# A change to a kernel

A Trainium2 kernel in raw Bass. Each change is traced through the code before it is run; then its result is given, and at the end why.

## The inputs

From the reference program:

~~~python
D_MODEL = 1024
BATCH = 1
SEQ = 1024
DEPTH = 2
CHUNK = 64
HEAD_DIM = 64
MIX_WIDTH = D_MODEL
H_A = 4
BAND_A = 9
REL_CLIP = 128
H_B = 4
KV_B = 2
WINDOW_B = 128
BAND_B = WINDOW_B // CHUNK
H_C = 4
DQK_C = HEAD_DIM // 2
DV_C = HEAD_DIM
H_D = 4
H_IDX = 4
D_IDX = 32
TOPK_MAX = 256
Q_BLOCK = 128
D_FF = 4 * D_MODEL
ROPE_THETA = 10000.0
LN_EPS = 1e-5
DEEPNORM_ALPHA = (2 * DEPTH) ** 0.25
DEEPNORM_BETA = (8 * DEPTH) ** -0.25
IN_SIZES = (
    H_A * HEAD_DIM, H_A * HEAD_DIM, H_A * HEAD_DIM,
    H_B * HEAD_DIM, KV_B * HEAD_DIM, KV_B * HEAD_DIM,
    H_C * 2 * DQK_C, H_C * 2 * DQK_C, H_C * DV_C,
    H_D * HEAD_DIM, HEAD_DIM, HEAD_DIM,
    H_IDX * D_IDX, D_IDX, H_IDX,
)
P_IN = sum(IN_SIZES)
kernel_name = "hybrid_chunk_causal_headgroups"
_drawn_inputs = setup_inputs
def setup_inputs(seed: int = 0) -> dict:
    key = jax.random.key(seed)
    ks = jax.random.split(key, 11)
    f32 = jnp.float32
    return {
        "x": jax.random.normal(ks[0], (BATCH, SEQ, D_MODEL), f32),
        "w_in": jax.random.normal(ks[1], (DEPTH, D_MODEL, P_IN), f32) * D_MODEL ** -0.5,
        "rel_bias": jax.random.normal(ks[2], (DEPTH, H_A, 2 * REL_CLIP + 1), f32) * 0.1,
        "sinks": jax.random.normal(ks[3], (DEPTH, H_B), f32) * 0.5,
        "diff_lambda": jax.random.normal(ks[4], (DEPTH, 4, DQK_C), f32) * 0.1,
        "diff_subln_g": 1.0 + 0.02 * jax.random.normal(ks[5], (DEPTH, DV_C), f32),
        "w_out": jax.random.normal(ks[6], (DEPTH, MIX_WIDTH, D_MODEL), f32) * (MIX_WIDTH ** -0.5 * DEEPNORM_BETA),
        "ln_g": 1.0 + 0.02 * jax.random.normal(ks[7], (DEPTH, 2, D_MODEL), f32),
        "ln_b": 0.02 * jax.random.normal(ks[8], (DEPTH, 2, D_MODEL), f32),
        "w_up": jax.random.normal(ks[9], (DEPTH, D_MODEL, D_FF), f32) * D_MODEL ** -0.5,
        "w_down": jax.random.normal(ks[10], (DEPTH, D_FF, D_MODEL), f32) * (D_FF ** -0.5 * DEEPNORM_BETA),
    }
def setup_inputs(seed=0):
    import zlib
    import numpy as np
    out = dict(_drawn_inputs(seed))
    spreads = {}
    factors = {'rel_bias': 32.944, 'sinks': 8.0, 'diff_lambda': 6.775, 'diff_subln_g': 8.0}
    for name, (base, spread) in spreads.items():
        noise = np.random.default_rng([zlib.crc32(name.encode()), seed]).standard_normal(out[name].shape)
        drawn = base * np.exp(spread * noise) if base else spread * noise
        out[name] = __import__('jax').numpy.asarray(drawn.astype(out[name].dtype))
    for name, factor in factors.items():
        out[name] = (out[name] * factor).astype(out[name].dtype)
    return out
~~~

## The kernel

This version passes the check below. Parts that the changes do not touch are left out, as marked.

~~~python
from contextlib import ExitStack
import numpy as np
import concourse.bass as bass
from concourse import mybir
F32 = mybir.dt.float32
F32R = mybir.dt.float32r
BF16 = mybir.dt.bfloat16
I32 = mybir.dt.int32
U8 = mybir.dt.uint8
ALU = mybir.AluOpType
ACT = mybir.ActivationFunctionType
AX_X = mybir.AxisListType.X
D_MODEL, SEQ, DEPTH, CHUNK, HD = 1024, 1024, 2, 64, 64
P = 128
TILES = SEQ // P
KT = D_MODEL // P
H = 4
D_FF = 4 * D_MODEL
BAND_A, REL_CLIP = 9, 128
TOPK = 256
H_IDX, D_IDX = 4, 32
DQK_C = 32
LN_EPS = 1e-5
ALPHA = (2 * DEPTH) ** 0.25
BIG = 1e30
W = 512
BLK = 256
A_Q, A_K, A_V = 0, 256, 512
B_Q, B_K, B_V = 768, 1024, 1152
C_Q, C_K, C_V = 1280, 1536, 1792
D_Q, D_K, D_V = 2048, 2304, 2368
I_Q, P_IN = 2432, 2596
N_ABC, N_D, N_I = D_Q, I_Q - D_Q, P_IN - I_Q
GROUPS = [(I_Q, P_IN), (D_Q, I_Q)] + [(W * j, W * j + W) for j in (2, 3, 1, 0)]
RING = 4
RAW_RING = 3
BAND_T = 5
A_W = BAND_T * P
B_W = 2 * P
FF_CHUNKS = D_FF // W
FIRST_SEL = TOPK // P
SEL = list(range(FIRST_SEL, TILES))
SEL_N = [P * (i + 1) for i in SEL]
SEL_AT = [sum(SEL_N[:j]) for j in range(len(SEL))]
NSEL = len(SEL)
BY_DVE, BY_ACT = [4, 3, 1], [5, 2, 0]
COL = {j: c for c, j in enumerate(BY_DVE + BY_ACT)}
TAKE_AFTER = {10: 2, 23: 3}
SLAB_OUT = KT * len(GROUPS)
SLAB_UP0 = SLAB_OUT + 2 * 2 * KT
LAST = FF_CHUNKS - 1
N_SLABS = SLAB_UP0 + 2 * KT + 2 * KT * LAST + 2 * KT
def slab_up(c):
    return SLAB_UP0 if c == 0 else SLAB_UP0 + 2 * KT * c
def hidden_place(n):
    c, b = divmod(n, 8)
    half, f = divmod(b, 4) if c == 0 else (b % 2, b // 2)
    return c, f, half
def down_place(n):
    c, b = divmod(n, 16)
    if c < LAST:
        return c, b // 8, b % 8, b % 8
    half, col, t = b // 8, b // 4 % 2, b % 4
    return c, col, 4 * half + t, 4 * col + t
def slab_down(c):
    return SLAB_UP0 + 2 * KT * (c + 1) + (KT if c < LAST else 0)
def turn_bank(n):
    return 2 * (n % 4) + 1 if n >= 40 else n % 4
# ... lines 69 to 81 left out
def _plan_releases():
    used, out, sums = 0, [], {}
    for start, n, name, tail in sorted(slab_runs()):
        assert start == len(out)
        for _ in range(n - len(tail)):
            used += 1
            out.append(("w_used", used))
        for events in tail:
            sums[name] = sums.get(name, 0) + events
            out.append((name, sums[name]))
    assert len(out) == N_SLABS
    return out
RELEASE = _plan_releases()
HEADS = [(kind, h) for kind in "CABD" for h in range(H)]
UNITS = [(hd, i) for hd in range(len(HEADS)) for i in range(TILES)]
S_OF = []
for _hd, _i in UNITS:
    _n = 1 + (S_OF[-1][-1] if S_OF else -1)
    S_OF.append([_n, _n + 1] if HEADS[_hd][0] == "C" else [_n])
UNIT_OF = [u for u, ss in enumerate(S_OF) for _ in ss]
N_UNITS, N_S = len(UNITS), len(UNIT_OF)
PB = 5
C_UNITS = H * TILES
STACK_DMAS = {"C": 12, "A": 5, "B": 5, "D": 5}
STACK_SLAB = SLAB_OUT + RING
def stacked_count(hd):
    return 16 * sum(STACK_DMAS[HEADS[g][0]] for g in range(hd % 2, hd + 1, 2))
def key_tiles(kind, i):
    return range({"A": max(0, i - BAND_T + 1), "B": max(0, i - 1), "C": 0, "D": 0}[kind], i + 1)
def tile_groups(kind, i):
    t = list(key_tiles(kind, i))
    return [t[j:j + 4] for j in range(0, len(t), 4)]
TURNS = []
QK_TURN, P_TURN, P_SLOT = {}, {}, {}
def _plan_turns():
    def qk(p):
        for j in range(4):
            QK_TURN[p, j] = len(TURNS)
            TURNS.append(("qk", p, j))
    qk(0)
    slot = 0
    for u, (hd, i) in enumerate(UNITS):
        for g in range(len(tile_groups(HEADS[hd][0], i))):
            P_TURN[u, g], P_SLOT[u, g] = len(TURNS), slot
            slot += 1
            TURNS.append(("p", u, g))
        if next_pair_after(u):
            qk(hd // 2 + 1)
def next_pair_after(u):
    return u % (2 * TILES) == TILES + 1 and u // (2 * TILES) + 1 < len(HEADS) // 2
_plan_turns()
def n_groups(u):
    return len(tile_groups(HEADS[UNITS[u][0]][0], UNITS[u][1]))
def last_turn(u):
    return P_TURN[u, n_groups(u) - 1]
def last_slot(u):
    return P_SLOT[u, n_groups(u) - 1]
def build(nc, x_in, w_in, bias_in, sinks_in, lam_in, subln_in, w_out, ln_g, ln_b, w_up, w_down,
          ident_in, cs64_in, cs32_in, bmask_in, lam0_in, selc_in, resid, out):
    with ExitStack() as ctx:
        sem_names = """w_hi w_lo w_used t_ready t_hi t_lo p_ready p_out i_rope i_turned i_out
            i_ready i_relu i_acc roped qk_ready p_turned s_ready s_scored s_exp c_mixed pv_group
            o_out mix_done o_ready o_sum x_loaded gb_loaded ln_done u_ready u_relu u_square
            u_hi u_lo d_ready d_sum stored misc_loaded bias_loaded bias_ready chain lam_exp lam_dot
            k_candidate k_counted
            qk_hi qk_lo ik_hi ik_lo i_stacked""".split()
        S = {n: ctx.enter_context(nc.semaphore(n)) for n in sem_names}
        w_loaded = [ctx.enter_context(nc.semaphore(f"w_loaded{j}")) for j in range(RAW_RING)]
        stacked = [ctx.enter_context(nc.semaphore(f"stacked{j}")) for j in range(2)]
        const_loaded = ctx.enter_context(nc.semaphore("const_loaded"))
        x_first = ctx.enter_context(nc.semaphore("x_first"))
        at = [nc.sbuf_base]
        def region(n):
            at[0] = -(-at[0] // 32) * 32
            at[0] += n
            return at[0] - n
        def tensor(name, shape, dtype, offset=None):
            size = int(np.prod(shape[1:])) * mybir.dt.size(dtype)
            return nc.alloc_sbuf_tensor_at(name, [P] + list(shape[1:]), dtype,
                                           offset=region(size) if offset is None else offset)
        X0 = region(4 * SEQ * TILES + 512)
        x = tensor("x", [P, TILES, D_MODEL], F32, X0)
# ... lines 164 to 166 left out
        compared = tensor("compared", [P, 2, SEQ], U8)
        R1 = region(8 * D_MODEL * TILES)
        xhi = tensor("xhi", [P, KT, SEQ], F32R, R1)
        xlo = tensor("xlo", [P, KT, SEQ], F32R, R1 + 4 * KT * SEQ)
        mix = tensor("mix", [P, 4, TILES, W // 2], F32, R1)
        r = R1 + 4 * TILES * D_MODEL
        q_parts = [tensor(f"q_part{j}", [P, SEQ], F32R, r + 4 * SEQ * j) for j in range(2)]
        k_parts = [tensor(f"k_part{j}", [P, SEQ], F32R, r + 4 * SEQ * (2 + j)) for j in range(2)]
# ... lines 175 to 177 left out
        probT = [tensor(f"probT{j}", [P, W], F32, r + 4 * W * j) for j in range(3)]
        probT.append(tensor("probT3", [P, W], F32))
        assert r + 12 * W <= R1 + 8 * D_MODEL * TILES
        R2 = region(4 * TILES * (N_ABC + N_D))
        raw = tensor("raw", [P, N_ABC // BLK, TILES, BLK], F32, R2)
        blk_bytes = 4 * TILES * BLK
        iq_parts = [tensor(f"iq_part{j}", [P, SEQ], F32R, R2 + 4 * SEQ * j) for j in range(2)]
        ik_parts = [tensor(f"ik_part{j}", [P, SEQ], F32R, R2 + 4 * SEQ * (2 + j)) for j in range(2)]
# ... lines 186 to 196 left out
        wlo = [tensor(f"wlo{j}", [P, W], F32R) for j in range(RING)]
        V0 = region(16 * SEQ)
        rot1 = tensor("rot1", [P, SEQ], F32, V0)
        rot2 = tensor("rot2", [P, SEQ], F32, V0 + 4 * SEQ)
        relu_i = [tensor(f"relu_i{j}", [P, SEQ], F32, V0 + 4 * SEQ * (2 + j)) for j in range(2)]
        hidden = [tensor(f"hidden{j}", [P, W], F32, V0 + 4 * W * j) for j in range(4)]
        free_mix = [R1 + 4 * SEQ * j for j in range(4)]
        free_c = [R2 + 5 * blk_bytes + 4 * SEQ * j for j in range(3)]
        free_v = [V0, V0 + 4 * SEQ, V0 + 12 * SEQ, R1 + 3 * blk_bytes]
        stack_c = [[tensor(f"stack_c{s_}{j}", [P, SEQ], F32R, o) for j, o in enumerate(places)]
                   for s_, places in enumerate((free_mix, free_v))]
        stack_64 = [[tensor(f"stack_64{s_}{j}", [P, SEQ], F32R, o) for j, o in enumerate(places)]
                    for s_, places in enumerate((free_c, free_v[:3]))]
        squares = tensor("squares", [P, 4, BLK], F32, R2 + 5 * blk_bytes + 12 * SEQ)
        late1 = tensor("late1", [P, SEQ], F32, R2)
        late2 = tensor("late2", [P, SEQ], F32, R2 + 4 * SEQ)
        prob = [tensor(f"prob{j}", [P, SEQ], F32, X0 + score_bytes + 4 * SEQ * j) for j in range(4)]
        prob.append(tensor("prob4", [P, SEQ], F32, V0 + 8 * SEQ))
        assert score_bytes + 16 * SEQ <= 4 * SEQ * TILES + 512
        signs = tensor("signs", [P, 2, SEQ], BF16, X0 + score_bytes + 8 * SEQ)
        ident = tensor("ident", [P, P], F32)
        cs64 = tensor("cs64", [P, 2, TILES, 32], F32)
        cs32 = tensor("cs32", [P, 2, TILES, 16], F32)
        bmask = tensor("bmask", [P, B_W], F32)
        zero = tensor("zero", [P, 1], F32)
        selc = tensor("selc", [P, 3, NSEL], F32)
        sinks = tensor("sinks", [P, H], F32)
        nsinks = tensor("nsinks", [P, H], F32)
        lam4 = tensor("lam4", [P, 4, DQK_C], F32)
        lam0 = tensor("lam0", [P, 2], F32)
        subln = tensor("subln", [P, DV], F32)
        ldot = tensor("ldot", [P, 2], F32)
        lexp = tensor("lexp", [P, 2], F32)
        ldum = tensor("ldum", [P, DQK_C], F32)
        nlam = tensor("nlam", [P, 1], F32)
        wi = tensor("wi", [P, TILES, H_IDX], F32)
        count = tensor("count", [P, NSEL], F32)
        count2 = tensor("count2", [P, NSEL], F32)
        sgn = tensor("sgn", [P, NSEL], F32)
        rank = tensor("rank", [P, NSEL], F32)
        limit = tensor("limit", [P, NSEL], F32)
        cand2 = tensor("cand2", [P, NSEL], I32)
        cand = tensor("cand", [P, NSEL], I32)
        flip = tensor("flip", [P, NSEL], I32)
        thr = tensor("thr", [P, NSEL], F32)
        nmax = tensor("nmax", [P, 8], F32)
        rsum = tensor("rsum", [P, 8], F32)
        sinkp = tensor("sinkp", [P, 8], F32)
        rinv = tensor("rinv", [P, 2], F32)
        ratio = tensor("ratio", [P, 2], F32)
        bn = tensor("bn", [P, TILES, 2, 6], F32)
        mv = tensor("mv", [P, TILES, 2], F32)
        ms = tensor("ms", [P, 32], F32)
        rs1 = tensor("rs1", [P, 32], F32)
        rs2 = tensor("rs2", [P, 32], F32)
        rsi = tensor("rsi", [P, 32], I32)
        assert at[0] <= nc.sbuf_usable_end, (at[0], nc.sbuf_usable_end)
        ps = ctx.enter_context(nc.psum_tensor("ps", [P, 8, W], F32))
        def block(c0, n, t0=0, nt=TILES):
            return raw[:, c0 // BLK, t0:t0 + nt, c0 % BLK:c0 % BLK + n]
        first = ctx.enter_context(ExitStack())
        blk = first.enter_context(nc.Block())
        @blk.sync
        def _(sp):
            sp.dma_start(x[:], x_in.rearrange("b (t p) d -> p (b t) d", p=P)).then_inc(x_first, 16)
            sp.dma_start(resid, x_in.rearrange("b s d -> (b s) d")).then_inc(x_first, 16)
            sp.dma_start(ident[:], ident_in).then_inc(const_loaded, 16)
            sp.dma_start(cs64[:], cs64_in).then_inc(const_loaded, 16)
            sp.dma_start(cs32[:], cs32_in).then_inc(const_loaded, 16)
            sp.dma_start(bmask[:], bmask_in).then_inc(const_loaded, 16)
            sp.dma_start(selc[:], selc_in).then_inc(const_loaded, 16)
            sp.wait_ge(x_first, 32)
            sp.wait_ge(const_loaded, 80)
        @blk.vector
        def _(dve):
            nc.vector.memset(zero[:], 0.0).then_inc(S["chain"], 1)
            dve.wait_ge(S["chain"], 1)
# ... lines 274 to 280 left out
        def of_layer(a):
            n = len(a.shape)
            names = " ".join("abcdef"[:n])
            return a[bass.ds(layer, 1)].rearrange(f"{names} -> ({names[:3]}) {names[4:]}")
# ... lines 285 to 300 left out
        def _(sp):
            for dst, src in ((sinks[:], sinks_in), (subln[:], subln_in), (lam0[:], lam0_in)):
                sp.dma_start(dst, src[bass.ds(layer, 1)].partition_broadcast(P).rearrange("p a b -> p (a b)")
                             ).then_inc(S["misc_loaded"], 16)
            sp.dma_start(lam4[:], lam_in[bass.ds(layer, 1)].partition_broadcast(P).rearrange(
                "p a b c -> p (a b) c")).then_inc(S["misc_loaded"], 16)
            def stack(hd):
                kind, h = HEADS[hd]
                sp.wait_ge(S["qk_lo"], 4 * (hd // 2 + 1))
                if hd >= 2:
                    sp.wait_ge(S["s_ready"], S_OF[TILES * (hd - 1) - 1][-1] + 1)
                r0 = HD * (h % 2)
                if kind == "C":
# ... lines 314 to 338 left out
        def _(pool):
            for n in range(N_SLABS):
                _, _, a, b = slab_source(n)
                j, w, loaded = n % RING, b - a, wraw[n % RAW_RING][:, 0:b - a]
                pool.wait_ge(w_loaded[n % RAW_RING], 16 * (n // RAW_RING + 1))
                if n >= RING:
                    done, value = RELEASE[n - RING]
                    pool.wait_ge(S[done], value)
                nc.gpsimd.tensor_copy(whi[j][:, 0:w], loaded).then_inc(S["w_hi"], 1)
                pool.wait_ge(S["w_hi"], n + 1)
                nc.gpsimd.tensor_tensor(wlo[j][:, 0:w], loaded, whi[j][:, 0:w].bitcast(F32),
                                        ALU.subtract).then_inc(S["w_lo"], 1)
        @blk.tensor
        def _(pe):
            mm = nc.tensor.matmul
            def turn_stream(cols, base, tiles=range(TILES), before=lambda t: None):
                for t in tiles:
                    for c in range(2):
# ... lines 357 to 366 left out
            def of_x(t, k):
                return x[:, t, P * k:P * k + P]
            def of_mix(t, k):
                return mix[:, k // 2, t, P * (k % 2):P * (k % 2) + P]
# ... lines 371 to 388 left out
            def project(g):
                def free(t):
                    if g == 2:
                        pe.wait_ge(S["i_relu"], NSEL * H_IDX)
                    elif g > 0:
                        pe.wait_ge(S["p_out"], 8 * (g - 1) + t + 1)
                a, b = GROUPS[g]
                product(KT * g, b - a, xhi, xlo, free, S["p_ready"])
# ... lines 397 to 400 left out
            for j in range(4):
                for t in range(4):
                    tt = 4 * (j % 2) + t
                    n = P if j < 2 else D_IDX
                    last = nc.tensor.transpose(ps[0:n, j, P * t:P * t + P],
                                               raw_i[:, tt, P * (j // 2):P * (j // 2) + n], ident[:])
                last.then_inc(S["i_turned"], 1)
            pe.wait_ge(S["i_stacked"], 16 * 3 * (H_IDX + 1))
            for v in range(NSEL * H_IDX):
# ... lines 410 to 413 left out
                for c in range(0, n, W):
                    e = min(n, c + W)
                    last = mm(ps[:, bank + c // W, 0:e - c], iq[h][0:3 * D_IDX, P * i:P * i + P],
                              ik[0:3 * D_IDX, c:e], start=True, stop=True)
# ... lines 418 to 420 left out
            def turn_wait(n):
                if n < 2:
                    return
                what, a, b = TURNS[n - 2]
                if what == "qk":
                    pe.wait_ge(S["qk_lo"], 4 * a + b + 1)
                else:
                    pe.wait_ge(S["p_turned"], P_SLOT[a, b] + 1)
            def turn_qk(p):
                kind, h = HEADS[2 * p]
                q = {"A": A_Q, "B": B_Q, "C": C_Q, "D": 0}[kind] + HD * h
                k = {"A": A_K + HD * h, "B": B_K, "C": C_K + HD * h, "D": D_K - D_Q}[kind]
                for j in range(4):
                    n = QK_TURN[p, j]
                    turn_wait(n)
                    for t in range(4):
                        tt, c = 4 * (j % 2) + t, q if j < 2 else k
                        src = raw_d[:, tt, c:c + P] if kind == "D" else raw[:, c // BLK, tt, c % BLK:c % BLK + P]
                        last = nc.tensor.transpose(ps[:, 4 + n % 2, P * t:P * t + P], src, ident[:])
                    last.then_inc(S["qk_ready"], 1)
            def score(u):
                hd, i = UNITS[u]
# ... lines 443 to 446 left out
                n = P * (i + 1) - k0
                for m, s in enumerate(S_OF[u]):
                    if s >= 2:
                        pe.wait_ge(S["s_scored"], s - 1)
                    for c in range(0, n, W):
                        z = min(n, c + W)
                        o = ps[:, 2 * (s % 2) + c // W, 0:z - c]
                        at_q, at_k = slice(P * i, P * i + P), slice(k0 + c, k0 + z)
                        if kind == "C":
                            q, k = stack_c[hd % 2][2 * m:2 * m + 2]
                            last = mm(o, q[0:3 * DQK_C, at_q], k[0:3 * DQK_C, at_k], start=True, stop=True)
                        else:
                            q, k, k_lo = stack_64[hd % 2]
                            mm(o, q[:, at_q], k[:, at_k], start=True, stop=False)
                            last = mm(o, q[0:HD, at_q], k_lo[0:HD, at_k], start=False, stop=True)
                    last.then_inc(S["s_ready"], 1)
            def turn_p(u, g):
                hd, i = UNITS[u]
                groups = tile_groups(HEADS[hd][0], i)
                turn_wait(P_TURN[u, g])
                for j in range(len(groups[g])):
                    c = P * (4 * g + j)
                    last = nc.tensor.transpose(ps[:, 4 + P_TURN[u, g] % 2, P * j:P * j + P],
                                               prob[S_OF[u][0] % PB][:, c:c + P], ident[:])
                last.then_inc(S["qk_ready"], 1)
            def values(kind, h, kt):
                if kind == "D":
                    return raw_d[:, kt, D_V - D_Q:D_V - D_Q + HD]
                c = {"A": A_V + HD * h, "B": B_V + HD * (h // 2), "C": C_V + HD * h}[kind]
                return raw[:, c // BLK, kt, c % BLK:c % BLK + HD]
            def pv(u, g):
                hd, i = UNITS[u]
                kind, h = HEADS[hd]
                groups = tile_groups(kind, i)
                pe.wait_ge(S["p_turned"], P_SLOT[u, g] + 1)
                if g == 0 and u >= 2:
                    pe.wait_ge(S["o_out"], u - 1)
                for j, kt in enumerate(groups[g]):
                    last = mm(ps[:, 6 + u % 2, 0:HD], probT[P_SLOT[u, g] % 4][:, P * j:P * j + P],
                              values(kind, h, kt), start=(g == 0 and j == 0),
                              stop=(g == len(groups) - 1 and j == len(groups[g]) - 1))
                last.then_inc(S["pv_group"], 1)
# ... lines 489 to 492 left out
            score(1)
            for u in range(N_UNITS + 1):
                if u + 2 < N_UNITS:
                    score(u + 2)
                if u < N_UNITS:
                    if HEADS[UNITS[u][0]][0] == "C":
                        pe.wait_ge(S["c_mixed"], u + 1)
                    else:
                        pe.wait_ge(S["s_exp"], S_OF[u][-1] + 1)
                    for g in range(n_groups(u)):
                        turn_p(u, g)
                if u:
                    for g in range(n_groups(u - 1)):
                        pv(u - 1, g)
                if u < N_UNITS and next_pair_after(u):
                    p = UNITS[u][0] // 2 + 1
                    if HEADS[2 * p][0] in "BD":
# ... lines 510 to 606 left out
        def _(act):
            def split_hi(dst, base, groups=range(16)):
                for n in groups:
                    t, c = divmod(n, 2)
                    act.wait_ge(S["t_ready"], base + n + 1)
                    nc.scalar.activation(dst[:, 4 * c:4 * c + 4, P * t:P * t + P],
                                         ps[:, turn_bank(base + n), :].rearrange("p (j q) -> p j q", j=4),
                                         ACT.Copy).then_inc(S["t_hi"], 1)
            def take_projection(g):
                a, b = GROUPS[g]
                for t in range(TILES):
                    if g < 2:
                        dst, src = (raw_i, raw_d)[g][:, t, 0:b - a], ps[:, t, 0:b - a]
                    else:
                        dst = raw[:, a // BLK:b // BLK, t, :]
                        src = ps[:, t, 0:b - a].rearrange("p (c n) -> p c n", n=BLK)
                    act.wait_ge(S["p_ready"], 8 * g + t + 1)
                    nc.scalar.activation(dst, src, ACT.Copy).then_inc(S["p_out"], 1)
            split_hi(xhi, 0)
            act.wait_ge(S["lam_dot"], 1)
            nc.scalar.activation(lexp[:], ldot[:], ACT.Exp).then_inc(S["lam_exp"], 1)
            take_projection(0)
            take_projection(1)
# ... lines 630 to 634 left out
            for h in range(H_IDX + 1):
                act.wait_ge(S["ik_lo"], 2 if h < H_IDX else 4)
                for j, part in enumerate((0, 1, 0) if h < H_IDX else (0, 0, 1)):
                    dst, src, row = (iq[h], iq_parts[part], D_IDX * h) if h < H_IDX else (ik, ik_parts[part], 0)
                    act.dma_start(dst[D_IDX * j:D_IDX * j + D_IDX, :].bitcast(F32),
                                  src[row:row + D_IDX, :].bitcast(F32)).then_inc(S["i_stacked"], 16)
            for v in range(NSEL * H_IDX):
                n, bank = P * (SEL[v // H_IDX] + 1), 2 * (v % 4)
# ... lines 643 to 648 left out
            for bit in range(31):
                act.wait_ge(S["k_candidate"], bit + 1)
                for m, j in enumerate(BY_ACT):
# ... lines 652 to 654 left out
                    nc.scalar.activation(signs[:, (3 * bit + m) % 2, 0:n],
                                         scores[:, SEL_AT[j]:SEL_AT[j] + n], ACT.Sign,
                                         bias=cand[:, c:c + 1].bitcast(F32),
                                         accum_out=count[:, c:c + 1]).then_inc(S["k_counted"], 1)
                if bit + 1 in TAKE_AFTER:
                    take_projection(TAKE_AFTER[bit + 1])
# ... lines 661 to 664 left out
            def take_turn(n):
                what, a, b = TURNS[n]
                act.wait_ge(S["qk_ready"], n + 1)
                if what == "qk":
                    if b == 0 and a >= 1:
                        for s_ in range(2):
                            act.wait_ge(stacked[s_], stacked_count(2 * a - 2 + s_))
                    dst = (q_parts if b < 2 else k_parts)[0][:, W * (b % 2):W * (b % 2) + W]
                    nc.scalar.activation(dst, ps[:, 4 + n % 2, :], ACT.Copy).then_inc(S["qk_hi"], 1)
                else:
                    hd, i = UNITS[a]
                    w = P * len(tile_groups(HEADS[hd][0], i)[b])
                    slot = P_SLOT[a, b]
                    if slot >= 4:
                        act.wait_ge(S["pv_group"], slot - 3)
                    nc.scalar.activation(probT[slot % 4][:, 0:w], ps[:, 4 + n % 2, 0:w], ACT.Copy
                                         ).then_inc(S["p_turned"], 1)
            def exponent(u):
                hd, i = UNITS[u]
                kind, h = HEADS[hd]
                n = P * len(key_tiles(kind, i))
                for s in S_OF[u]:
                    act.wait_ge(S["s_scored"], s + 1)
                    b = prob[s % PB][:, 0:n]
                    last = nc.scalar.activation(b, b, ACT.Exp, bias=nmax[:, s % 8:s % 8 + 1], scale=-1.0,
                                                accum_out=rsum[:, s % 8:s % 8 + 1])
                    if kind == "B":
                        last = nc.scalar.activation(sinkp[:, s % 8:s % 8 + 1], sinks[:, h:h + 1], ACT.Exp,
                                                    bias=nmax[:, s % 8:s % 8 + 1])
                    last.then_inc(S["s_exp"], 1)
            for j in range(4):
                take_turn(QK_TURN[0, j])
            exponent(0)
            exponent(1)
            for u in range(N_UNITS):
                for g in range(n_groups(u)):
                    take_turn(P_TURN[u, g])
                if next_pair_after(u):
                    for j in range(4):
                        take_turn(QK_TURN[UNITS[u][0] // 2 + 1, j])
                if u + 2 < N_UNITS:
                    exponent(u + 2)
            def load_norm(j):
                for dst, src in ((gain, ln_g), (shift, ln_b)):
                    act.dma_start(dst[:], of_layer(src)[j:j + 1, :].partition_broadcast(P).rearrange(
                        "p a d -> p (a d)")).then_inc(S["gb_loaded"], 16)
            act.wait_ge(S["mix_done"], 1)
# ... lines 712 to 715 left out
            def relu(n):
                act.wait_ge(S["u_ready"], n + 1)
                if n >= 4:
                    act.wait_ge(S["u_lo"], n - 3)
                _, f, half = hidden_place(n)
                nc.scalar.activation(hidden[n % 4][:], ps[:, 2 * f + half, :], ACT.Relu).then_inc(S["u_relu"], 1)
            def hidden_hi(n):
                c, f, half = hidden_place(n)
                act.wait_ge(S["u_square"], n + 1)
                nc.scalar.activation(hhi[c % 2][:, f, W * half:W * half + W], hidden[n % 4][:],
                                     ACT.Copy).then_inc(S["u_hi"], 1)
            def take_hidden(first, n):
                for m in range(first, first + n):
                    relu(m)
                    if m > first:
                        hidden_hi(m - 1)
                hidden_hi(first + n - 1)
# ... lines 733 to 744 left out
        def _(dve):
            v_ = nc.vector
            steps = [0]
            def then(ins):
                steps[0] += 1
                ins.then_inc(S["chain"], 1)
                dve.wait_ge(S["chain"], steps[0])
            def then_next_but_one(ins):
                steps[0] += 1
                ins.then_inc(S["chain"], 1)
                dve.wait_ge(S["chain"], steps[0] - 1)
            def rsqrt(v, n, a, b, ib):
                then(v_.tensor_scalar(ib[:, 0:n], v.bitcast(I32), 1, None, ALU.arith_shift_right))
                then(v_.tensor_scalar(a.bitcast(I32), ib[:, 0:n], -1.0, 1597463007.0, ALU.mult, ALU.add))
                for _ in range(4):
                    then(v_.tensor_tensor(b, a, a, ALU.mult))
                    then(v_.tensor_tensor(b, b, v, ALU.mult))
                    then(v_.tensor_scalar(b, b, -0.5, 1.5, ALU.mult, ALU.add))
                    then(v_.tensor_tensor(a, a, b, ALU.mult))
            def split_lo(dst, hi, base, groups=range(16)):
                for n in groups:
                    t, c = divmod(n, 2)
                    dve.wait_ge(S["t_hi"], base + n + 1)
                    at_ = (slice(None), slice(4 * c, 4 * c + 4), slice(P * t, P * t + P))
                    v_.tensor_tensor(dst[at_], ps[:, turn_bank(base + n), :].rearrange("p (j q) -> p j q", j=4),
                                     hi[at_].bitcast(F32), ALU.subtract).then_inc(S["t_lo"], 1)
# ... lines 771 to 788 left out
            then(v_.tensor_scalar(subln[:], subln[:], lam0[:, 1:2], None, ALU.mult))
            v_.tensor_scalar(nsinks[:], sinks[:], -1.0, None, ALU.mult).then_inc(S["lam_dot"], 1)
            split_lo(xlo, xhi, 0)
            dve.wait_ge(S["lam_exp"], 1)
# ... lines 793 to 821 left out
            def seg(j):
                return scores[:, SEL_AT[j]:SEL_AT[j] + SEL_N[j]]
            def compare(j, threshold, op, total):
                c = COL[j]
                return v_.tensor_scalar(compared[:, c % 2, 0:SEL_N[j]], seg(j), threshold, 0.0, op,
                                        ALU.add, accum_out=total[:, c:c + 1])
            for j in COL:
                then_next_but_one(compare(j, 0.0, ALU.is_ge, count))
            dve.wait_ge(S["chain"], steps[0])
            then(v_.tensor_scalar(sgn[:], count[:], float(TOPK), None, ALU.is_ge))
            then(v_.tensor_tensor(rank[:], sgn[:], selc[:, 0, :], ALU.mult))
            then(v_.tensor_tensor(rank[:], rank[:], selc[:, 1, :], ALU.add))
            v_.tensor_copy(limit[:, 0:3], rank[:, 0:3])
            then(v_.scalar_tensor_tensor(out=limit[:, 3:6], in0=rank[:, 3:6], scalar=2.0,
                                         in1=selc[:, 2, 3:6], op0=ALU.mult, op1=ALU.subtract))
            then(v_.tensor_scalar(sgn[:], sgn[:], 2.0, -1.0, ALU.mult, ALU.add))
            for j in COL:
                ins = v_.tensor_scalar(seg(j), seg(j), sgn[:, COL[j]:COL[j] + 1], None, ALU.mult)
            v_.memset(cand[:, 0:3], 1 << 30)
            v_.memset(cand[:, 3:6], (1 << 30) - (1 << 31)).then_inc(S["k_candidate"], 1)
            dve.wait_ge(S["k_candidate"], 1)
            for bit in range(30, -1, -1):
                for j in BY_DVE:
                    then_next_but_one(compare(j, cand[:, COL[j]:COL[j] + 1].bitcast(F32), ALU.is_ge, count))
                v_.tensor_scalar(cand2[:], cand[:], (1 << bit) >> 1, None, ALU.bitwise_xor)
                dve.wait_ge(S["chain"], steps[0])
                dve.wait_ge(S["k_counted"], 3 * (31 - bit))
# ... lines 849 to 852 left out
                dve.wait_ge(S["k_candidate"], 32 - bit)
            then(v_.tensor_scalar(cand[:, 3:6], cand[:, 3:6], 0x7FFFFFFF, None, ALU.bitwise_and))
            then(v_.memset(flip[:], 1))
            then(v_.tensor_tensor(cand2[:, 3:6], cand[:, 3:6], flip[:, 3:6], ALU.add))
            for j in BY_ACT:
                then_next_but_one(compare(j, cand2[:, COL[j]:COL[j] + 1].bitcast(F32), ALU.is_ge, count))
            dve.wait_ge(S["chain"], steps[0])
            then(v_.tensor_tensor(flip[:, 3:6], count[:, 3:6], rank[:, 3:6], ALU.is_ge))
            then(v_.tensor_tensor(cand[:, 3:6], cand[:, 3:6], flip[:, 3:6], ALU.add))
            then(v_.tensor_tensor(thr[:], cand[:].bitcast(F32), sgn[:], ALU.mult))
            for j in COL:
                ins = v_.tensor_scalar(seg(j), seg(j), sgn[:, COL[j]:COL[j] + 1], None, ALU.mult)
            then(ins)
            dve.wait_ge(S["p_out"], 8 * 4)
# ... lines 867 to 869 left out
            def above():
                for j in COL:
                    then(compare(j, thr[:, COL[j]:COL[j] + 1], ALU.is_gt, count2))
                then(v_.tensor_scalar(count2[:], count2[:], -1.0, float(TOPK), ALU.mult, ALU.add))
            def select(j):
                n, c = SEL_N[j], COL[j]
                eq, run = late1[:, 0:n], late2[:, 0:n]
                then(v_.tensor_scalar(eq, seg(j), thr[:, c:c + 1], None, ALU.is_equal))
                then(v_.tensor_tensor_scan(run, eq, eq, 0.0, ALU.add, ALU.max))
                then(v_.scalar_tensor_tensor(out=eq, in0=run, scalar=count2[:, c:c + 1], in1=eq,
                                             op0=ALU.is_le, op1=ALU.mult))
                then(v_.scalar_tensor_tensor(out=eq, in0=seg(j), scalar=thr[:, c:c + 1], in1=eq,
                                             op0=ALU.is_gt, op1=ALU.add))
                then(v_.tensor_scalar(seg(j), eq, -1.0, BIG, ALU.add, ALU.mult))
            def scale_bias(h):
                then(v_.tensor_scalar(bias_a[:, h], bias_a[:, h], HD ** 0.5, None, ALU.mult))
                v_.memset(bias_a[0:CHUNK, h, A_W - CHUNK:A_W], -BIG)
                then(v_.memset(bias_a[CHUNK:P, h, 0:CHUNK], -BIG))
            def weigh(u):
                hd, i = UNITS[u]
                kind, h = HEADS[hd]
                n = P * len(key_tiles(kind, i))
                for s in S_OF[u]:
                    dve.wait_ge(S["s_ready"], s + 1)
                    if s >= PB:
                        dve.wait_ge(S["qk_ready"], last_turn(UNIT_OF[s - PB]) + 1)
                    src = ps[:, 2 * (s % 2):2 * (s % 2) + 2, :].rearrange("p b n -> p (b n)")
                    if kind == "C" or (kind == "D" and i < FIRST_SEL):
                        then(v_.memset(src[0:CHUNK, n - CHUNK:n], -BIG))
                        add = zero[:, 0:1].broadcast_to((P, n))
                    elif kind == "A":
                        add = bias_a[:, h, A_W - n:A_W]
                    elif kind == "B":
                        add = bmask[:, B_W - n:B_W]
                    else:
                        add = seg(i - FIRST_SEL)
                    v_.tensor_tensor_reduce(
                        out=prob[s % PB][:, 0:n], in0=src[:, 0:n], in1=add,
                        scale=-((DQK_C if kind == "C" else HD) ** -0.5),
                        scalar=nsinks[:, h:h + 1] if kind == "B" else 3e38,
                        op0=ALU.add, op1=ALU.min, accum_out=nmax[:, s % 8:s % 8 + 1]
                    ).then_inc(S["s_scored"], 1)
            def mix_maps(u):
                _, i = UNITS[u]
                n = P * (i + 1)
                s0, s1 = S_OF[u]
                dve.wait_ge(S["s_exp"], s1 + 1)
                then(v_.reciprocal(ratio[:, 0:1], rsum[:, s1 % 8:s1 % 8 + 1]))
                then(v_.tensor_scalar(ratio[:, 1:2], ratio[:, 0:1], rsum[:, s0 % 8:s0 % 8 + 1], nlam[:, 0:1],
                                      ALU.mult, ALU.mult))
                p0, p1 = prob[s0 % PB][:, 0:n], prob[s1 % PB][:, 0:n]
                v_.scalar_tensor_tensor(out=p0, in0=p1, scalar=ratio[:, 1:2], in1=p0,
                                        op0=ALU.mult, op1=ALU.add).then_inc(S["c_mixed"], 1)
            def take_output(u):
                hd, i = UNITS[u]
                kind, h = HEADS[hd]
                s = S_OF[u][0] % 8
                dve.wait_ge(S["s_exp"], S_OF[u][-1] + 1)
                if kind == "B":
                    then(v_.tensor_tensor(rsum[:, s:s + 1], rsum[:, s:s + 1], sinkp[:, s:s + 1], ALU.add))
                then(v_.reciprocal(rinv[:, u % 2:u % 2 + 1], rsum[:, s:s + 1]))
                dve.wait_ge(S["pv_group"], last_slot(u) + 1)
                v_.tensor_scalar(mix[:, "ABCD".index(kind), i, HD * h:HD * h + HD], ps[:, 6 + u % 2, 0:HD], rinv[:, u % 2:u % 2 + 1],
                                 None, ALU.mult).then_inc(S["o_out"], 1)
            def square_c(t0):
                o = mix[:, 2, t0:t0 + 4, :]
                then(v_.tensor_tensor(squares[:], o, o, ALU.mult))
                then(v_.tensor_reduce(ms[:, 4 * t0:4 * t0 + 16].rearrange("p (t h) -> p t h", t=4),
                                      squares[:].rearrange("p t (h d) -> p t h d", d=HD), AX_X, ALU.add))
            def norm_c(t0):
                o = mix[:, 2, t0:t0 + 4, :].rearrange("p t (h d) -> p t h d", d=HD)
                shape = (P, 4, H, HD)
                sc = rs1[:, 4 * t0:4 * t0 + 16].rearrange("p (t h) -> p t h", t=4).unsqueeze(3)
                then(v_.tensor_tensor(o, o, sc.broadcast_to(shape), ALU.mult))
                then(v_.tensor_tensor(o, o, subln[:].unsqueeze(1).unsqueeze(1).broadcast_to(shape), ALU.mult))
            def split_pair(p):
                for j in range(4):
                    at_ = (slice(None), slice(W * (j % 2), W * (j % 2) + W))
                    hi, lo = q_parts if j < 2 else k_parts
                    dve.wait_ge(S["qk_hi"], 4 * p + j + 1)
                    v_.tensor_tensor(lo[at_], ps[:, 4 + QK_TURN[p, j] % 2, :], hi[at_].bitcast(F32),
                                     ALU.subtract).then_inc(S["qk_lo"], 1)
            def between(u):
                hd, i = UNITS[u]
                if hd == 2 and i < H:
                    if i == 0:
                        dve.wait_ge(S["bias_loaded"], 16)
                    scale_bias(i)
                if hd == 4:
                    if i == 1:
                        dve.wait_ge(S["o_out"], C_UNITS)
                    if i in (1, 2):
                        square_c(4 * (i - 1))
                    if i == 3:
                        then(v_.tensor_scalar(ms[:], ms[:], 1.0 / HD, LN_EPS, ALU.mult, ALU.add))
                        rsqrt(ms[:], 32, rs1[:], rs2[:], rsi)
                    if i in (4, 5):
                        norm_c(4 * (i - 4))
                if hd == 6 and i in (1, 2):
                    rope(block(B_Q, BLK, 4 * (i - 1), 4), 4, cs64, 32, 4 * (i - 1), 4, (late1, late2))
                if hd == 6 and i in (3, 4):
                    rope(block(B_K, P, 4 * (i - 3), 4), 2, cs64, 32, 4 * (i - 3), 4, (late1, late2))
                if hd == 6 and i == 4:
                    v_.memset(flip[:], 0).then_inc(S["roped"], 1)
                if hd == 7 and i in (3, 5):
                    t0 = 2 * (i - 3)
                    rope(raw_d[:, t0:t0 + 4, 0:5 * HD], 5, cs64, 32, t0, 4, (late1, late2))
                if hd == 7 and i == 5:
                    v_.memset(flip[:], 0).then_inc(S["roped"], 1)
                if hd == 8 and i == 1:
                    above()
                if hd in (9, 10, 11) and i in (0, 4):
                    select(2 * (hd - 9) + i // 4)
            split_pair(0)
            weigh(0)
            weigh(1)
            mix_maps(0)
            for u in range(N_UNITS):
                if u + 1 < C_UNITS:
                    mix_maps(u + 1)
                if u + 2 < N_UNITS:
                    weigh(u + 2)
                if u:
                    take_output(u - 1)
                if next_pair_after(u):
                    split_pair(UNITS[u][0] // 2 + 1)
                between(u)
            take_output(N_UNITS - 1)
            dve.wait_ge(S["o_out"], N_UNITS)
            v_.memset(flip[:], 0).then_inc(S["mix_done"], 1)
            split_lo(mlo, mhi, 16)
            dve.wait_ge(S["x_loaded"], 16)
            def sum_out(half):
                for n in range(8 * half, 8 * half + 8):
                    g, t = n // 4 % 2, 4 * half + n % 4
                    dve.wait_ge(S["o_ready"], n + 1)
                    xs = x[:, t, W * g:W * g + W]
                    v_.scalar_tensor_tensor(out=xs, in0=xs, scalar=ALPHA, in1=ps[:, n % 8, :],
                                            op0=ALU.mult, op1=ALU.add).then_inc(S["o_sum"], 1)
                dve.wait_ge(S["o_sum"], 8 * half + 8)
            def norm(t0):
                for t in range(t0, t0 + 4):
                    for j in range(2):
                        ins = v_.bn_stats(bn[:, t, j, :], x[:, t, W * j:W * j + W])
                then(ins)
                for t in range(t0, t0 + 4):
                    ins = v_.bn_aggr(mv[:, t, :], bn[:, t, :, :])
                then(ins)
                then(v_.tensor_scalar(ms[:, 0:4], mv[:, t0:t0 + 4, 1], LN_EPS, None, ALU.add))
                rsqrt(ms[:, 0:4], 4, rs1[:, 0:4], rs2[:, 0:4], rsi)
                for t in range(t0, t0 + 4):
# ... lines 1021 to 1023 left out
                    then(v_.tensor_tensor(xs, xs, gain[:], ALU.mult))
                    v_.tensor_tensor(xs, xs, shift[:], ALU.add).then_inc(S["ln_done"], 1)
            sum_out(0)
            dve.wait_ge(S["gb_loaded"], 32)
# ... lines 1028 to 1032 left out
            def square(n):
                dve.wait_ge(S["u_relu"], n + 1)
                v_.tensor_tensor(hidden[n % 4][:], hidden[n % 4][:], hidden[n % 4][:], ALU.mult
                                 ).then_inc(S["u_square"], 1)
            def hidden_lo(n):
                c, f, half = hidden_place(n)
                at_ = (slice(None), f, slice(W * half, W * half + W))
                dve.wait_ge(S["u_hi"], n + 1)
                v_.tensor_tensor(hlo[c % 2][at_], hidden[n % 4][:], hhi[c % 2][at_].bitcast(F32),
                                 ALU.subtract).then_inc(S["u_lo"], 1)
            def take_hidden(first, n):
                for m in range(first, first + n):
                    square(m)
                    if m > first:
                        hidden_lo(m - 1)
                hidden_lo(first + n - 1)
            def sum_down(first, count_):
                for n in range(first, first + count_):
                    c, col, t, bank = down_place(n)
                    dve.wait_ge(S["d_ready"], n + 1)
                    xs = x[:, t, W * col:W * col + W]
                    if c == 0:
                        ins = v_.scalar_tensor_tensor(out=xs, in0=xs, scalar=ALPHA, in1=ps[:, bank, :],
                                                      op0=ALU.mult, op1=ALU.add)
                    else:
                        ins = v_.tensor_tensor(xs, xs, ps[:, bank, :], ALU.add)
                    ins.then_inc(S["d_sum"], 1)
            take_hidden(0, 4)
# ... lines 1061 to 1073 left out
DV = HD
def constants():
    def cs(dim):
        inv = np.float32(10000.0) ** (-np.arange(0, dim, 2, dtype=np.float32) / np.float32(dim))
        ang = (np.arange(SEQ, dtype=np.float32)[:, None] * inv[None, :].astype(np.float32)).astype(np.float32)
        both = np.stack([np.cos(ang), np.sin(ang)]).astype(np.float32)
        return np.ascontiguousarray(both.reshape(2, TILES, P, dim // 2).transpose(2, 0, 1, 3))
# ... lines 1081 to 1093 left out
def kernel(x, w_in, rel_bias, sinks, diff_lambda, diff_subln_g, w_out, ln_g, ln_b, w_up, w_down):
# ... lines 1095 to 1108 left out
    aps = [nc.dram_tensor(n, a.shape, mybir.dt.from_np(a.dtype), kind="ExternalInput").ap()
           for n, a in arrays.items()]
    resid = nc.dram_tensor("resid", (SEQ, D_MODEL), F32).ap()
    out = nc.dram_tensor("out_x", (1, SEQ, D_MODEL), F32, kind="ExternalOutput").ap()
# ... lines 1113 to 1116 left out
~~~

## The check

Each version is built for the chip and then run in the instruction-level simulator with its race detector on. The run must end, and the outputs must be finite and agree with the reference within bounds. A version can fail by a data race, a semaphore race, a deadlock, NaN or inf, wrong values, a read of memory that it has not written, or a refusal by the build. The simulator fills memory that was never written with NaN and refuses most reads of bytes that still belong to an earlier tile. The race detector takes semaphore waits and drains, with what follows from them, as order. Queue order serves between TensorE's matmuls and transposes, except in the row-tile case below; on another engine it does not order a compute instruction's write after an earlier compute instruction's read, whatever the distance. It also counts as data races, when nothing orders them, two engines on one PSUM bank and 32-partition quadrant, reads included; two matmuls from different row tiles of one tiling mode into one bank and quadrant; and two Pool instructions in which different Q7 cores both read or both write the same 16 partitions, the cores being counted from each operand's start partition. A wait on an engine's compute instruction covers its earlier compute instructions. Most reads of SBUF or PSUM bytes last written under another tensor's name are refused, padding included.

## Change 1, to the kernel above

~~~diff
--- before.py
+++ after.py
@@ -100,8 +100,10 @@
     S_OF.append([_n, _n + 1] if HEADS[_hd][0] == "C" else [_n])
 UNIT_OF = [u for u, ss in enumerate(S_OF) for _ in ss]
 N_UNITS, N_S = len(UNITS), len(UNIT_OF)
-PB = 5
 C_UNITS = H * TILES
+STATS = 16
+PROB_OF = [s % 6 if UNIT_OF[s] < C_UNITS else s % 5 for s in range(N_S)]
+BEFORE = [max([r for r in range(s) if PROB_OF[r] == PROB_OF[s]], default=None) for s in range(N_S)]
 STACK_DMAS = {"C": 12, "A": 5, "B": 5, "D": 5}
 STACK_SLAB = SLAB_OUT + RING
 def stacked_count(hd):
@@ -212,6 +214,7 @@
         late2 = tensor("late2", [P, SEQ], F32, R2 + 4 * SEQ)
         prob = [tensor(f"prob{j}", [P, SEQ], F32, X0 + score_bytes + 4 * SEQ * j) for j in range(4)]
         prob.append(tensor("prob4", [P, SEQ], F32, V0 + 8 * SEQ))
+        prob.append(tensor("prob5", [P, SEQ], F32, R1 + 3 * blk_bytes + 4 * SEQ))
         assert score_bytes + 16 * SEQ <= 4 * SEQ * TILES + 512
         signs = tensor("signs", [P, 2, SEQ], BF16, X0 + score_bytes + 8 * SEQ)
         ident = tensor("ident", [P, P], F32)
@@ -239,9 +242,9 @@
         cand = tensor("cand", [P, NSEL], I32)
         flip = tensor("flip", [P, NSEL], I32)
         thr = tensor("thr", [P, NSEL], F32)
-        nmax = tensor("nmax", [P, 8], F32)
-        rsum = tensor("rsum", [P, 8], F32)
-        sinkp = tensor("sinkp", [P, 8], F32)
+        nmax = tensor("nmax", [P, STATS], F32)
+        rsum = tensor("rsum", [P, STATS], F32)
+        sinkp = tensor("sinkp", [P, STATS], F32)
         rinv = tensor("rinv", [P, 2], F32)
         ratio = tensor("ratio", [P, 2], F32)
         bn = tensor("bn", [P, TILES, 2, 6], F32)
@@ -467,7 +470,7 @@
                 for j in range(len(groups[g])):
                     c = P * (4 * g + j)
                     last = nc.tensor.transpose(ps[:, 4 + P_TURN[u, g] % 2, P * j:P * j + P],
-                                               prob[S_OF[u][0] % PB][:, c:c + P], ident[:])
+                                               prob[PROB_OF[S_OF[u][0]]][:, c:c + P], ident[:])
                 last.then_inc(S["qk_ready"], 1)
             def values(kind, h, kt):
                 if kind == "D":
@@ -685,12 +688,12 @@
                 n = P * len(key_tiles(kind, i))
                 for s in S_OF[u]:
                     act.wait_ge(S["s_scored"], s + 1)
-                    b = prob[s % PB][:, 0:n]
-                    last = nc.scalar.activation(b, b, ACT.Exp, bias=nmax[:, s % 8:s % 8 + 1], scale=-1.0,
-                                                accum_out=rsum[:, s % 8:s % 8 + 1])
+                    b = prob[PROB_OF[s]][:, 0:n]
+                    last = nc.scalar.activation(b, b, ACT.Exp, bias=nmax[:, s % STATS:s % STATS + 1], scale=-1.0,
+                                                accum_out=rsum[:, s % STATS:s % STATS + 1])
                     if kind == "B":
-                        last = nc.scalar.activation(sinkp[:, s % 8:s % 8 + 1], sinks[:, h:h + 1], ACT.Exp,
-                                                    bias=nmax[:, s % 8:s % 8 + 1])
+                        last = nc.scalar.activation(sinkp[:, s % STATS:s % STATS + 1], sinks[:, h:h + 1], ACT.Exp,
+                                                    bias=nmax[:, s % STATS:s % STATS + 1])
                     last.then_inc(S["s_exp"], 1)
             for j in range(4):
                 take_turn(QK_TURN[0, j])
@@ -891,8 +894,8 @@
                 n = P * len(key_tiles(kind, i))
                 for s in S_OF[u]:
                     dve.wait_ge(S["s_ready"], s + 1)
-                    if s >= PB:
-                        dve.wait_ge(S["qk_ready"], last_turn(UNIT_OF[s - PB]) + 1)
+                    if BEFORE[s] is not None:
+                        dve.wait_ge(S["qk_ready"], last_turn(UNIT_OF[BEFORE[s]]) + 1)
                     src = ps[:, 2 * (s % 2):2 * (s % 2) + 2, :].rearrange("p b n -> p (b n)")
                     if kind == "C" or (kind == "D" and i < FIRST_SEL):
                         then(v_.memset(src[0:CHUNK, n - CHUNK:n], -BIG))
@@ -904,26 +907,26 @@
                     else:
                         add = seg(i - FIRST_SEL)
                     v_.tensor_tensor_reduce(
-                        out=prob[s % PB][:, 0:n], in0=src[:, 0:n], in1=add,
+                        out=prob[PROB_OF[s]][:, 0:n], in0=src[:, 0:n], in1=add,
                         scale=-((DQK_C if kind == "C" else HD) ** -0.5),
                         scalar=nsinks[:, h:h + 1] if kind == "B" else 3e38,
-                        op0=ALU.add, op1=ALU.min, accum_out=nmax[:, s % 8:s % 8 + 1]
+                        op0=ALU.add, op1=ALU.min, accum_out=nmax[:, s % STATS:s % STATS + 1]
                     ).then_inc(S["s_scored"], 1)
             def mix_maps(u):
                 _, i = UNITS[u]
                 n = P * (i + 1)
                 s0, s1 = S_OF[u]
                 dve.wait_ge(S["s_exp"], s1 + 1)
-                then(v_.reciprocal(ratio[:, 0:1], rsum[:, s1 % 8:s1 % 8 + 1]))
-                then(v_.tensor_scalar(ratio[:, 1:2], ratio[:, 0:1], rsum[:, s0 % 8:s0 % 8 + 1], nlam[:, 0:1],
+                then(v_.reciprocal(ratio[:, 0:1], rsum[:, s1 % STATS:s1 % STATS + 1]))
+                then(v_.tensor_scalar(ratio[:, 1:2], ratio[:, 0:1], rsum[:, s0 % STATS:s0 % STATS + 1], nlam[:, 0:1],
                                       ALU.mult, ALU.mult))
-                p0, p1 = prob[s0 % PB][:, 0:n], prob[s1 % PB][:, 0:n]
+                p0, p1 = prob[PROB_OF[s0]][:, 0:n], prob[PROB_OF[s1]][:, 0:n]
                 v_.scalar_tensor_tensor(out=p0, in0=p1, scalar=ratio[:, 1:2], in1=p0,
                                         op0=ALU.mult, op1=ALU.add).then_inc(S["c_mixed"], 1)
             def take_output(u):
                 hd, i = UNITS[u]
                 kind, h = HEADS[hd]
-                s = S_OF[u][0] % 8
+                s = S_OF[u][0] % STATS
                 dve.wait_ge(S["s_exp"], S_OF[u][-1] + 1)
                 if kind == "B":
                     then(v_.tensor_tensor(rsum[:, s:s + 1], rsum[:, s:s + 1], sinkp[:, s:s + 1], ALU.add))
@@ -985,15 +988,16 @@
             weigh(1)
             mix_maps(0)
             for u in range(N_UNITS):
+                if u + 2 < N_UNITS:
+                    weigh(u + 2)
                 if u + 1 < C_UNITS:
                     mix_maps(u + 1)
-                if u + 2 < N_UNITS:
-                    weigh(u + 2)
-                if u:
-                    take_output(u - 1)
+                if u >= 2:
+                    take_output(u - 2)
                 if next_pair_after(u):
                     split_pair(UNITS[u][0] // 2 + 1)
                 between(u)
+            take_output(N_UNITS - 2)
             take_output(N_UNITS - 1)
             dve.wait_ge(S["o_out"], N_UNITS)
             v_.memset(flip[:], 0).then_inc(S["mix_done"], 1)
~~~

### Trace

1. The diff in its order:
   - `PB` goes; `STATS = 16`, `PROB_OF` (s % 6 in the C units, s % 5 after) and `BEFORE` (the last earlier score in the same slot) arrive.
   - `prob5` is placed at `R1 + 3 * blk_bytes + 4 * SEQ`.
   - `nmax`, `rsum`, `sinkp` grow from 8 to 16 columns.
   - `turn_p`, `exponent`, `weigh`, `mix_maps` index by `PROB_OF`, and the last three and `take_output` by `% STATS`; the `weigh` wait on `qk_ready` uses `BEFORE`.
   - The DVE loop becomes `weigh(u + 2)`, `mix_maps(u + 1)`, `take_output(u - 2)`, with `take_output(N_UNITS - 2)` added after it.

2. Names and space. `UNIT_OF`, `N_S` and `C_UNITS` exist before `PROB_OF`. The stats growth is 3 × 32 = 96 bytes per partition, and `prob5` takes an explicit offset without a new region. The full total cannot be formed because tensors are left out. Operand kinds do not change: SBUF fp32 in all cases.

3. Whose bytes does `prob5` hold? `blk_bytes` = 4·8·256 = 8192, so it covers R1+28672 to R1+32768. `stack_c[1][3]` is at R1+24576, 4096 bytes long, and ends exactly at 28672. `free_mix` covers R1+0 to 16384, C's part of `mix` covers 16384 to 24576, and `r` starts at 32768. The overlaps are `xhi` (k = 7) and `mix[:, 3, 4:8]`.

4. Can `xhi` still be in use when `prob5` is first written? The first write is `weigh(2)`, s = 5, after `dve.wait_ge(S["s_ready"], 6)`. The stacks of head 0 already overwrite `xhi` at `free_mix`, and `probT0` to `probT2` lie in `xlo`, so this layout puts all projections before the scores. Lines 489 to 492 are left out, as is `product`. The `s_ready` increments come from PE after its own reads, and the products consumed split results signalled by `t_lo`, which orders DVE's earlier `xhi` reads too. The first read of `prob5` is `exponent(2)`, after `s_scored` ≥ 6, over the same columns 0:n that `weigh` wrote.

5. Can `mix` be read through the `prob5` name? The last C score in slot 5 is s = 59, unit 29. D outputs write `mix[:, 3, i]` for i = 4..7 from unit 100 on, all four heads filling 256 columns. `mix` is turned only after `mix_done`, so each byte has been rewritten under `mix`. DVE has by then waited on later `qk_ready` values, which through `c_mixed` cover its own last read of these bytes, in `mix_maps(29)`.

6. Slot reuse in C. `weigh(u + 2)` handles s = 2u+4 and 2u+5, whose earlier holders are 2u−2 and 2u−1, both of unit u−1.
   - u = 0: s = 4, 5, `BEFORE` is None and the slots are fresh.
   - u = 1: s = 6, 7 wait on the last turn of unit 0. PE turned it after `c_mixed` ≥ 1, given by `mix_maps(0)` before the loop.
   - u = 29: s = 62, 63 wait on unit 28, mixed in trip 27.
   
   Is DVE's own read of `p1` ordered before the overwrite? The turn waits on `c_mixed`, which that reading instruction raises; the `qk_ready` wait therefore covers it.

7. The change of modulus. s = 64 (slot 4) has predecessor 58, unit 29; s = 65 (slot 0) has 60; s = 66 has 61, both unit 30; s = 67 and 68 have 62 and 63, unit 31; s = 69 has 64. `weigh(35)` in trip 33 waits for the turn of unit 31, whose `mix_maps(31)` ran in trip 30. s = 70 has 65, the old distance of five. Each wait names a turn PE reaches earlier.

8. Do the statistics survive the later `take_output`? In trip u, `rsum` for score 2(u−2) = 2u−4 is read while ACT may write 2u+5 at the most: a spread of 9, which 8 columns would not hold and 16 do. Column reuse is eight C units later: `exponent(u + 8)` follows `s_scored` from trip u+6, and `take_output(u)` is in trip u+2 on the same queue, covered by that wait. For `nmax`, `take_output(u)` waits on `s_exp` before `weigh(u + 8)` rewrites the column. After C the distance is 16 units.

9. Does the loop deadlock? Trip u:
   - `weigh(u + 2)` needs PE's `score(u + 2)`, which waits for s_scored of unit u+1 at the latest, from trip u−1.
   - `mix_maps(u + 1)` needs `exponent(u + 1)`, in ACT's trip u−1, after turning unit u−1, mixed in DVE trip u−2.
   - `take_output(u - 2)` needs `pv(u - 2)` in PE's trip u−1. That waits `o_out` ≥ u−3, given by `take_output(u - 4)` in DVE trip u−2.
   
   `probT` reuse waits on `pv_group` as far back as unit u−2, also PE's trip u−1. No cycle appears.

10. Pair changes, u = 9: `split_pair(1)` comes after `take_output(7)`, whose `pv(7)` is PE's trip 8, before `turn_qk(1)`. PE's third turn waits on `qk_lo`, which DVE reaches after that. This closes.

11. `between(u)` at head 4, i = 1 is u = 33: `dve.wait_ge(S["o_out"], C_UNITS)` asks for 32. Is it still reachable with outputs a trip later? `take_output(31)` ran in trip 33 before `between`, and brings exactly 32. `square_c` then reads complete C outputs. The margin is zero but sufficient.

12. PSUM banks 6 and 7: `pv(u)` in bank 6 + u%2 waits `o_out` ≥ u−1, so the read by `take_output(u - 2)` is finished; `pv(u - 1)` is in the other bank. `rinv[u % 2]` is rewritten two outputs later, with the `then(reciprocal)` of the output in between covering the old read. `ratio` column 1 is likewise covered by the waited reciprocal ahead of it. The Trainium skill's vector-engine page says a same-engine read-after-write is unsafe without a semaphore; each of these dependent pairs has its `then`.

13. End: trip 127 takes output 125, then 126 and 127 follow. `pv(127)` waits `o_out` ≥ 126, met by output 125. The final `o_out` wait of 128 is met before `mix_done`.

14. Weighing: the riskiest access is the write of `prob5` over `xhi` and its reuse after six scores; `s_ready` closes the first and `dve.wait_ge(S["qk_ready"], last_turn(UNIT_OF[BEFORE[s]]) + 1)` the second. The tightest count is `o_out` = 32 at u = 33, which is reached. No fault is found on the printed lines; the forecast is a pass.

Verdict before the run: it passes the check (chance of passing: 88 in 100).

### Result

The version passed the check.

## Why change 1 passed

A near version failed with a data race:

~~~text
RaceCondition: Single-core race (core 0)
READ(rsum_153) without proper synchronization with prior op WRITE(rsum_153) which is Activation instruction #218, but this READ is only synchronized with Activation instructions through #216.
Prior Instruction I-10815 : ACT Activation wait:S[s_scored]>=9 out=[dt.float32@prob2_122_set:[[1024, 128], [1, 640]], dt.float32@rsum_153_set:[[8, 128], [1, 1]]] in=[dt.float32@prob2_122_set:[[1024, 128], [1, 640]], dt.float32@nmax_152_set:[[8, 128], [1, 1]], -1, 0] func=ActivationFunctionType.Exp  update:S[s_exp]++1
[cut]
~~~

From that version to this one (the hunks that bear on the fault; 2 others are left out):

~~~diff
--- before.py
+++ after.py
@@ -102,4 +102,5 @@
 N_UNITS, N_S = len(UNITS), len(UNIT_OF)
 C_UNITS = H * TILES
+STATS = 16
 PROB_OF = [s % 6 if UNIT_OF[s] < C_UNITS else s % 5 for s in range(N_S)]
 BEFORE = [max([r for r in range(s) if PROB_OF[r] == PROB_OF[s]], default=None) for s in range(N_S)]
@@ -242,7 +243,7 @@
         flip = tensor("flip", [P, NSEL], I32)
         thr = tensor("thr", [P, NSEL], F32)
-        nmax = tensor("nmax", [P, 8], F32)
-        rsum = tensor("rsum", [P, 8], F32)
-        sinkp = tensor("sinkp", [P, 8], F32)
+        nmax = tensor("nmax", [P, STATS], F32)
+        rsum = tensor("rsum", [P, STATS], F32)
+        sinkp = tensor("sinkp", [P, STATS], F32)
         rinv = tensor("rinv", [P, 2], F32)
         ratio = tensor("ratio", [P, 2], F32)
@@ -689,9 +690,9 @@
                     act.wait_ge(S["s_scored"], s + 1)
                     b = prob[PROB_OF[s]][:, 0:n]
-                    last = nc.scalar.activation(b, b, ACT.Exp, bias=nmax[:, s % 8:s % 8 + 1], scale=-1.0,
-                                                accum_out=rsum[:, s % 8:s % 8 + 1])
+                    last = nc.scalar.activation(b, b, ACT.Exp, bias=nmax[:, s % STATS:s % STATS + 1], scale=-1.0,
+                                                accum_out=rsum[:, s % STATS:s % STATS + 1])
                     if kind == "B":
-                        last = nc.scalar.activation(sinkp[:, s % 8:s % 8 + 1], sinks[:, h:h + 1], ACT.Exp,
-                                                    bias=nmax[:, s % 8:s % 8 + 1])
+                        last = nc.scalar.activation(sinkp[:, s % STATS:s % STATS + 1], sinks[:, h:h + 1], ACT.Exp,
+                                                    bias=nmax[:, s % STATS:s % STATS + 1])
                     last.then_inc(S["s_exp"], 1)
             for j in range(4):
@@ -926,5 +927,5 @@
                 hd, i = UNITS[u]
                 kind, h = HEADS[hd]
-                s = S_OF[u][0] % 8
+                s = S_OF[u][0] % STATS
                 dve.wait_ge(S["s_exp"], S_OF[u][-1] + 1)
                 if kind == "B":
~~~

The easiest break is the statistics ring. `take_output(u - 2)` now runs after `weigh(u + 2)`. In trip 2 the DVE has released scores 8 and 9, and only then reads `rsum` for score 0. `mix_maps(3)` has waited for `s_exp` at 8, so score 7 is the last exponent known complete. Nothing orders the exponent of score 8 against that read.

The near version's message fits this. The write waits for `s_scored` >= 9, which is score 8, and is 640 columns wide, which is unit 4. With `s % 8` it lands in column 0, the column of score 0. The message does not print the reader; `take_output(0)` is the likely one.

In general the read is of score 2u−4 while 2u+5 may be written, a span of ten scores. `STATS = 16` with `s % STATS` keeps these columns apart. The older order read score 2u−2, a span of eight, which eight columns just held. The deciding rule comes from the message and the check: a read must be synchronised with the other engine's write to its bytes.

The new `prob5` slot is guarded separately, by the `qk_ready` wait through `BEFORE`.

On a chip. No chip run of this version is shown, and a pass in the simulator leaves that open.

The trace in hindsight. The forecast was right. Step 8 decided it: it gave the spread of 9 that eight columns would not hold, and the near version's run confirms it at score 8 against score 0.

Step 8 also says "After C the distance is 16 units". That is false just after C: score 64 (unit 32) reuses the column of score 48 (unit 24), a distance of 8, and score 78 (unit 46) that of score 62 (unit 31), a distance of 15. The finding stands.

Step 9 words the `probT` bound the wrong way round. Unit u−2 is the most recent unit that the `pv_group` wait can name; where units have one group each it reaches back to unit u−4. Its conclusion is unaffected.

Step 4 rested partly on left-out lines for the end of the `xhi` reads; the pass settles that doubt for the simulator. It also settles the zero margin of step 11, where `take_output(31)` brings `o_out` to exactly 32, and the absence of a deadlock in step 9.

To carry over. When a consumer is moved one trip later in a software pipeline, recount every small per-item ring it reads, not only the large buffers: the span from the oldest item still read to the newest that another engine may write must fit in the ring.
